# A change to a kernel

A Trainium2 kernel in raw Bass. Each change is traced through the code before it is run; then its result is given, and at the end why.

## The inputs

From the reference program:

~~~python
D_MODEL = 2048
BATCH = 1
SEQ = 512
DEPTH = 1
DEC_BATCH = 8
DEC_SEQ = 16
PAST_LEN = 256
CHUNK = 64
GLA_HEADS = 4
GLA_DK = D_MODEL // 2
GLA_DV = D_MODEL
GLA_DK_HEAD = GLA_DK // GLA_HEADS
GLA_DV_HEAD = GLA_DV // GLA_HEADS
GLA_GATE_RANK = 16
GLA_GATE_NORM = 16.0
CONV_CH = D_MODEL // 2
CONV_WIDTH = 31
PEER_HEADS = 8
PEER_NKEYS = 128
PEER_EXPERTS = PEER_NKEYS * PEER_NKEYS
PEER_DQ = 256
PEER_DQ_HALF = PEER_DQ // 2
PEER_TOPK = 16
PEER_BLOCK = 128
EPS = 1e-6
IN_WIDTHS = (GLA_DK, GLA_DK, GLA_DV, GLA_DV, GLA_GATE_RANK, 2 * CONV_CH, D_MODEL, D_MODEL)
D_IN = GLA_DK * 2 + GLA_DV * 2 + GLA_GATE_RANK + 2 * CONV_CH + 2 * D_MODEL
kernel_name = 'hybrid_gla_conformer_peer_stream_step'
_drawn_inputs = setup_inputs
def setup_inputs(seed: int = 0) -> dict:
    key = jax.random.key(seed)
    ks = jax.random.split(key, 32)
    D = D_MODEL
    L = DEPTH
    def nrm(k, shape, s):
        return jax.random.normal(k, shape, jnp.float32) * s
    return {
        'x_prompt': nrm(ks[0], (BATCH, SEQ, D), 1.0),
        'x_sample': nrm(ks[1], (DEC_BATCH, DEC_SEQ, D), 1.0),
        'state_gla': nrm(ks[2], (L, DEC_BATCH, GLA_HEADS, GLA_DK_HEAD, GLA_DV_HEAD), 0.1),
        'cache_conv': nrm(ks[3], (L, DEC_BATCH, CONV_WIDTH - 1, CONV_CH), 0.5),
        'c_prompt': nrm(ks[4], (BATCH, D), 1.0),
        'c_sample': nrm(ks[5], (DEC_BATCH, D), 1.0),
        'w_ada': nrm(ks[6], (L, D, 6 * D), 0.5 * D ** -0.5),
        'b_ada': nrm(ks[7], (L, 6 * D), 0.02),
        'g_pre_mix': 1.0 + nrm(ks[8], (L, D), 0.02),
        'g_post_mix': 1.0 + nrm(ks[9], (L, D), 0.02),
        'w_in': nrm(ks[10], (L, D, D_IN), D ** -0.5),
        'w_alpha_up': nrm(ks[11], (L, GLA_GATE_RANK, GLA_DK), GLA_GATE_RANK ** -0.5),
        'b_alpha': nrm(ks[12], (L, GLA_DK), 0.1),
        'g_gla_out': 1.0 + nrm(ks[13], (L, GLA_DV_HEAD), 0.02),
        'w_gla_o': nrm(ks[14], (L, GLA_DV, D), GLA_DV ** -0.5),
        'w_dw': nrm(ks[15], (L, CONV_WIDTH, CONV_CH), CONV_WIDTH ** -0.5),
        'b_dw': nrm(ks[16], (L, CONV_CH), 0.02),
        'g_conv_ln': 1.0 + nrm(ks[17], (L, CONV_CH), 0.02),
        'b_conv_ln': nrm(ks[18], (L, CONV_CH), 0.02),
        'w_conv_o': nrm(ks[19], (L, CONV_CH, D), CONV_CH ** -0.5),
        'w_out': nrm(ks[20], (L, D, D), D ** -0.5),
        'g_pre_ffn': 1.0 + nrm(ks[21], (L, D), 0.02),
        'g_post_ffn': 1.0 + nrm(ks[22], (L, D), 0.02),
        'w_pq': nrm(ks[23], (L, D, PEER_HEADS * PEER_DQ), D ** -0.5),
        'k_sub1': nrm(ks[24], (L, PEER_NKEYS, PEER_DQ_HALF), PEER_DQ_HALF ** -0.5),
        'k_sub2': nrm(ks[25], (L, PEER_NKEYS, PEER_DQ_HALF), PEER_DQ_HALF ** -0.5),
        'u_exp': nrm(ks[26], (L, PEER_EXPERTS, D), D ** -0.5),
        'v_exp': nrm(ks[27], (L, PEER_EXPERTS, D), 0.25),
    }
def setup_inputs(seed=0):
    import zlib
    import numpy as np
    out = dict(_drawn_inputs(seed))
    spreads = {}
    factors = {'g_gla_out': 2.719, 'b_conv_ln': 2.904, 'g_post_ffn': 8.0}
    for name, (base, spread) in spreads.items():
        noise = np.random.default_rng([zlib.crc32(name.encode()), seed]).standard_normal(out[name].shape)
        drawn = base * np.exp(spread * noise) if base else spread * noise
        out[name] = __import__('jax').numpy.asarray(drawn.astype(out[name].dtype))
    for name, factor in factors.items():
        out[name] = (out[name] * factor).astype(out[name].dtype)
    return out
~~~

## The kernel

This version passes the check below. Parts that the changes do not touch are left out, as marked.

~~~python
import itertools
from contextlib import ExitStack, contextmanager
import numpy as np
import concourse.bass as bass
from concourse import mybir
F32 = mybir.dt.float32
F32R = mybir.dt.float32r
U32 = mybir.dt.uint32
ALU = mybir.AluOpType
ACT = mybir.ActivationFunctionType
AX = mybir.AxisListType
P = 128
D = 2048
NP_TOK = 512
# ... lines 15 to 17 left out
TT = NTOK // P
TP = NP_TOK // P
# ... lines 20 to 24 left out
DVH = 512
DK = HEADS * DKH
DV = HEADS * DVH
# ... lines 28 to 35 left out
SLOTS = PH * TOPK
# ... lines 37 to 47 left out
K_ID, K_CUMP, K_RESTP, K_CUMS, K_RESTS, K_ONES, K_TRI, K_IOTA = (P * n for n in range(8))
# ... lines 49 to 77 left out
        self.eng, self.sem, self.base, self.n = eng, sem, 0, 0
# ... lines 79 to 85 left out
        self.outer, self.before = (self.base, self.n), self.base + self.n
        self.base, self.n, self.per = i * per + self.before, 0, per
# ... lines 88 to 90 left out
        self.base, self.n = self.before + steps * self.per, 0
# ... lines 92 to 95 left out
def _build(nc, a, stack):
# ... lines 97 to 102 left out
        before = len(stage_sems)
# ... lines 104 to 110 left out
    def sb(st, name, shape, dt=F32):
        return st.enter_context(nc.sbuf_tensor(name, shape, dt))
# ... lines 113 to 120 left out
    d_decay = dram("d_decay", (P, DK // P, 2 * TP + STREAMS))
# ... lines 122 to 137 left out
    ps = stack.enter_context(nc.psum_tensor("ps", [P, 8, NCOL], F32))
    ident = kc[:, K_ID:K_ID + P]
# ... lines 140 to 201 left out
    with stage() as (st, block):
# ... lines 203 to 235 left out
        def _(pool):
# ... lines 237 to 246 left out
            for k in range(KD):
                rows_k = x_t[:, TP, k].rearrange("p (j n) -> p j n", j=STREAMS)
# ... lines 249 to 261 left out
        def _(act):
# ... lines 263 to 265 left out
            def extras(c):
# ... lines 267 to 283 left out
                for k in affine_ks(c):
# ... lines 285 to 287 left out
                    act.activation(x_t[:, 0:TP, k], x_t[:, 0:TP, k], ACT.Identity, scale=mod_t[:, 1, k, 0:1],
# ... lines 289 to 378 left out
        def _(pe):
# ... lines 380 to 384 left out
            for c in range(NA):
# ... lines 386 to 402 left out
                if 0 <= t < TT:
                    pe.wait_ge(x_scaled, t + 1)
                    for g in range(4):
                        if t > 0:
                            pe.wait_ge(xt_taken, 4 * (t - 1) + g + 1)
                        for j in range(4):
                            mm = pe.transpose(ps[:, 4 + g, j * P:(j + 1) * P],
                                              x_rows[:, t, (4 * g + j) * P:(4 * g + j + 1) * P], ident)
# ... lines 411 to 428 left out
    def transpose_group(pe, G, g, src):
        pe.wait_ge(t_taken, G + 1)
        for j in range(4):
            mm = pe.transpose(ps[:, 4 + g, j * P:(j + 1) * P], src[:, j * P:(j + 1) * P], ident)
# ... lines 433 to 463 left out
    with stage() as (st, block):
# ... lines 465 to 469 left out
        decay = sb(st, "decay", [P, QK, 2 * TP + STREAMS])
# ... lines 471 to 563 left out
        def _(pe):
            pe.wait_ge(s_lrs, 2)
            for k in range(KD):
                for n0, n1, bank in ((0, TP, 5), (TP, TT, 6)):
# ... lines 568 to 571 left out
            def small(i, n):
# ... lines 573 to 580 left out
                elif n < NM - 1:
                    t, rest = (n - TT) // 2, (n - TT) % 2
                    pe.wait_ge(la_done, i * TT + (t + 1))
                    at = (K_RESTP if rest else K_CUMP) if t < TP else (K_RESTS if rest else K_CUMS)
                    mm = pe.matmul(small_bank(n), kc[:, at:at + P], la[:, t], start=True, stop=True)
                else:
                    for j in range(QK):
                        for t in range(TT):
                            w, at = (2, K_INDP) if t < TP else (STREAMS, K_INDS)
                            c0 = j * (2 * TP + STREAMS) + 2 * t
# ... lines 591 to 601 left out
            with pe.Fori(0, CT) as i:
                def turn_u(q):
                    if q == 0:
                        pe.wait_ge(s_cin, i * 48 + 48)
                        for t in range(TT):
                            mm = pe.transpose(ps[:, 5 + t // 4, t % 4 * P:t % 4 * P + P], u_in[:, t], ident)
# ... lines 608 to 616 left out
        def _(act):
# ... lines 618 to 625 left out
            def small(i, n):
# ... lines 627 to 643 left out
                else:
                    act.wait_ge(decay_free, i + 1)
                    lk.mark(act.activation(decay[:].rearrange("p j n -> p (j n)"),
                                           src[:, 0:QK * (2 * TP + STREAMS)], ACT.Exp, scale=1.0 / GATE_NORM))
# ... lines 648 to 830 left out
        @block.scalar
        def _(act):
            lk = link(act, "act")
            act.wait_ge(s_lnp, 16)
            for k in range(CT):
                act.wait_ge(s_cent, k + 1)
                if k > 1:
                    act.wait_ge(s_var, k - 1)
                act.activation(sq[:, k % 2], y_all[:, k], ACT.Square).then_inc(s_sq, 1)
            act.wait_ge(s_vs, 1)
            act.activation(rstd, rstd, ACT.Sqrt).then_inc(s_std, 1)
            split_hi(act, c_cv0, 0, acc_base)
            for k in range(CT):
                act.wait_ge(s_norm, k + 1)
                act.activation(y_all[:, k], y_all[:, k], ACT.Silu, scale=lnp[:, 0, k:k + 1],
                               bias=lnp[:, 1, k:k + 1]).then_inc(s_silu, 1)
                act.wait_ge(s_silu, k + 1)
                act.activation(act_hi[:, :, k], y_all[:, k].rearrange("p (t n) -> p t n", t=TT),
                               ACT.Copy).then_inc(s_yhi, 1)
            def gates(i, n):
                g = i * 2 + (g_cv0 + n)
                act.wait_ge(bank_free, g * TT + TT)
                for t in range(TT):
                    act.dma_start(gt[:, t], d_gates[t * P:(t + 1) * P, bass.ds(i * (2 * NCOL) + (D + n * NCOL), NCOL)]
                                  ).then_inc(s_gate, 16)
            def step(i, last):
                c, before = i + c_cv0, (i * 2 + g_cv0) * TT + acc_base
                split_hi(act, c, 1, before)
                gates(i, 0)
                split_hi(act, c, 2, before)
                act.wait_ge(acc_done, before + TT)
                split_hi(act, c, 3, before)
                gates(i, 1)
                if not last:
                    split_hi(act, c + 1, 0, before)
            for i in range(N_CV):
                step(i, i == N_CV - 1)
        @block.vector
        def _(dve):
            lk = link(dve, "dve")
            dve.wait_ge(s_sum, 1)
            for n0, n1, bank in ((0, NP_TOK, 5), (NP_TOK, NTOK, 6)):
                lk.mark(dve.tensor_scalar(mean[:, n0:n1], ps[:, bank, 0:n1 - n0], 1.0 / CC, None, ALU.mult))
            lk.sync()
            for k in range(CT):
                dve.tensor_tensor(y_all[:, k], y_all[:, k], mean, ALU.subtract).then_inc(s_cent, 1)
            dve.wait_ge(s_var, CT)
            for n0, n1, bank in ((0, NP_TOK, 1), (NP_TOK, NTOK, 2)):
                lk.mark(dve.tensor_scalar(rstd[:, n0:n1], ps[:, bank, 0:n1 - n0], 1.0 / CC, EPS, ALU.mult, ALU.add))
            lk.sync()
            dve.sem_inc(s_vs, 1)
            dve.wait_ge(s_std, 1)
            lk.mark(dve.reciprocal(rstd, rstd))
            lk.sync()
            split_lo(dve, c_cv0, 0)
            dve.wait_ge(s_cent, CT)
            for k in range(CT):
                dve.tensor_tensor(y_all[:, k], y_all[:, k], rstd, ALU.mult).then_inc(s_norm, 1)
            for k in range(CT):
                dve.wait_ge(s_yhi, k + 1)
                dve.tensor_tensor(act_lo[:, :, k], y_all[:, k].rearrange("p (t n) -> p t n", t=TT),
                                  act_hi[:, :, k].bitcast(F32), ALU.subtract).then_inc(s_ylo, 1)
            def take(i, n):
                g = i * 2 + (g_cv0 + n)
                dve.wait_ge(s_gate, i * (32 * TT) + (n + 1) * 16 * TT)
                for t in range(TT):
                    dve.wait_ge(acc_done, g * TT + (acc_base + t + 1))
                    dve.wait_ge(ob_free, (i * 2 + n) * TT + (t + 1))
                    dve.tensor_tensor(ob[:, t], ps[:, t], gt[:, t], ALU.mult).then_inc(bank_free, 1)
            for i in range(N_CV):
                split_lo(dve, i + c_cv0, 1)
                split_lo(dve, i + c_cv0, 2)
                take(i, 0)
                split_lo(dve, i + c_cv0, 3)
                if i < N_CV - 1:
                    split_lo(dve, i + c_cv0 + 1, 0)
                take(i, 1)
    ln_scope.close()
    c_o0, g_o0 = c_cv0 + N_CV, g_cv0 + 2 * N_CV
    NU = 2 * TP + STREAMS
# ... lines 911 to 917 stand in the diff
        q_st = sb(st, "q_st", [P, 2, 2, P])
        q_in1 = sb(st, "q_in1", [P, 2, 2, CHUNK])
        q_diag_s = sb(st, "q_diag_s", [P, 2, STREAMS * P])
        k_t = sb(st, "k_t", [P, 2, 2, P])
        att = sb(st, "att", [P, 2, P])
        k_rows = sb(st, "k_rows", [P, 4, DKH])
        state = sb(st, "state_sb", [P, 2, 2, DVH])
        dec = sb(st, "dec", [P, DK // P, NU])
        g_out = sb(st, "g_out", [P, DVH])
        sq = sb(st, "sq", [P, DVH])
        ss = sb(st, "ss3", [P, len(TILES), 4])
        o_sb = sb(st, "o_sb", [P, 2, DVH])
        s0 = nc.alloc_sbuf_tensor_at("s_zero_state", [P, 2 * STREAMS, DVH], F32, offset=split_at)
        s_in = [sem(f"s_in{n}") for n in range(NS)]
        s_gout, s_dec, s_s0 = sem("s_gout"), sem("s_dec"), sem("s_s0")
        s_clear = sem("s_clear")
        tr_ready, tr_taken = sem("tr_ready"), sem("tr_taken")
        at_ready, at_taken = sem("at_ready"), sem("at_taken")
        ds_ready, ds_taken = sem("ds_ready"), sem("ds_taken")
        k_ready, r_ready, o_ready, post_done = sem("k_ready"), sem("r_ready"), sem("o_ready"), sem("post_done")
        s_sq, s_ms, s_sd, s_rs = sem("s_sq"), sem("s_ms"), sem("s_sd"), sem("s_rs")
        ot_ready, ot_hi, ot_lo = sem("ot_ready"), sem("ot_hi"), sem("ot_lo")
        s_sp, s_st = sem("s_sp"), sem("s_st")
        def landed(eng, T):
            eng.wait_ge(s_in[T % NS], 80 * (T // NS + 1))
        def halves_before(T):
            h, t = divmod(T, TT)
            return h * HALVES + 2 * t
        def halves_after(T):
            return halves_before(T) + (2 if T % TT < TP else 2 * STREAMS)
        @block.sync
        def _(sp):
            def load(T):
                h, t = TILES[T]
                if T >= NS:
                    sp.wait_ge(o_ready, T - NS + 1)
                    sp.wait_ge(ds_ready, halves_after(T - NS))
                    sp.wait_ge(post_done, T - NS + 1)
                rows_t = slice(t * P, (t + 1) * P)
                for n, src in enumerate((d_qin, d_kin, d_kout)):
                    sp.dma_start(qk[:, T % NS, n], src[rows_t, h * DKH:(h + 1) * DKH]).then_inc(s_in[T % NS], 16)
                sp.dma_start(vt[:, T % NS], d_v[rows_t, h * DVH:(h + 1) * DVH]).then_inc(s_in[T % NS], 16)
                sp.dma_start(rt[:, T % NS], d_r[rows_t, h * DVH:(h + 1) * DVH]).then_inc(s_in[T % NS], 16)
            sp.dma_start(dec[:], d_decay).then_inc(s_dec, 16)
            load(0)
            sp.dma_start(g_out[:], a["g_gla_out"].broadcast_to([P, DVH])).then_inc(s_gout, 16)
# ... lines 964 to 970 stand in the diff
                        sp.dma_start(s0[:, 2 * j:2 * j + 2, :],
                                     a["state"][j, h * DKH:(h + 1) * DKH, :].rearrange("(k p) n -> p k n", p=P)
                                     ).then_inc(s_s0, 16)
                if T == TP:
                    for q in range(QPC):
                        load_quarter(sp, c_o0, q, rows(a["w_gla_o"], 0, q))
        @block.gpsimd
        def _(pool):
            pool.wait_ge(s_gout, 16)
            def gate_rows(T):
                landed(pool, T)
                pool.tensor_tensor(rt[:, T % NS], rt[:, T % NS], g_out[:], ALU.mult).then_inc(r_ready, 1)
            def mask_rows(T, j):
                h = T // TT
                if j >= 4:
                    pool.wait_ge(ds_ready, halves_before(T) + 2 * (j - 4) + 2)
                pool.tensor_scalar(k_rows[:, j % 4], qk[:, T % NS, 2], kc[:, K_INDS + j:K_INDS + j + 1], None,
                                   ALU.mult).then_inc(k_ready, 1)
            gate_rows(0)
            for T, (h, t) in enumerate(TILES):
                if T + 1 < len(TILES):
                    gate_rows(T + 1)
                if t == TP:
                    if h > 0:
                        pool.wait_ge(ds_ready, halves_after(T - TT))
                    for j in range(4):
                        mask_rows(T, j)
                    pool.wait_ge(ds_taken, halves_before(T))
                    pool.dma_start(a["out_sp"][h * DKH:(h + 1) * DKH, :].rearrange("(k p) n -> p k n", p=P),
                                   state[:, TP % 2]).then_inc(s_sp, 16)
                    for j in range(4, STREAMS):
                        mask_rows(T, j)
                    for j in range(STREAMS):
                        pool.wait_ge(ds_taken, halves_before(T) + 2 * j + 2)
                        pool.dma_start(a["out_ss"][j, h * DKH:(h + 1) * DKH, :].rearrange("(k p) n -> p k n", p=P),
                                       s0[:, 2 * j:2 * j + 2, :]).then_inc(s_st, 16)
            pool.wait_ge(s_sp, 16 * HEADS)
            pool.wait_ge(s_st, 16 * STREAMS * HEADS)
        def diag_s(k):
            return q_diag_s[:, k].rearrange("p (a b) -> p a b", b=ST_TOK)[:, 0:9 * STREAMS - 8:9, :]
        @block.tensor
        def _(pe):
            def turn(T):
                landed(pe, T)
                if T > 0:
                    pe.wait_ge(tr_taken, T)
                for n in range(2):
                    for k in range(2):
                        c0 = (2 * n + k) * P
                        mm = pe.transpose(ps[:, 0, c0:c0 + P], qk[:, T % NS, n, k * P:(k + 1) * P], ident)
                mm.then_inc(tr_ready, 1)
            def weights(T):
                pe.wait_ge(tr_taken, T + 1)
                if T > 0:
                    pe.wait_ge(at_taken, T)
                for k in range(2):
                    mm = pe.matmul(ps[:, 1, 0:P], k_t[:, T % 2, k], q_st[:, T % 2, k] if T % TT < TP else diag_s(k),
                                   start=k == 0, stop=k == 1)
                if T % TT < TP:
                    for k in range(2):
                        mm = pe.matmul(ps[:, 1, P:P + CHUNK], k_t[:, T % 2, k], q_in1[:, T % 2, k],
                                       start=k == 0, stop=k == 1)
                mm.then_inc(at_ready, 1)
            def half(T, n, lhs):
                m = halves_before(T) + n
                if m >= 3:
                    pe.wait_ge(ds_taken, m - 2)
                pe.matmul(ps[:, 4 + m % 3], lhs, vt[:, T % NS], start=True, stop=True).then_inc(ds_ready, 1)
            def inside(T, last):
                pe.wait_ge(at_taken, T + 1)
                if T >= 2:
                    pe.wait_ge(post_done, T - 1)
                mm = pe.matmul(ps[:, 2 + T % 2], att[:, T % 2], vt[:, T % NS], start=True, stop=last)
                if last:
                    mm.then_inc(o_ready, 1)
            def turn_o(T):
                pe.wait_ge(post_done, T + 1)
                if T > 0:
                    pe.wait_ge(ot_lo, T)
                for j in range(4):
                    mm = pe.transpose(ps[:, 7, j * P:(j + 1) * P], o_sb[:, T % 2, j * P:(j + 1) * P], ident)
                mm.then_inc(ot_ready, 1)
            pe.wait_ge(s_clear, 1)
            turn(0)
            weights(0)
            for T, (h, t) in enumerate(TILES):
                if T + 1 < len(TILES):
                    turn(T + 1)
                if t < TP:
                    for k in range(2):
                        half(T, k, qk[:, T % NS, 2, k * P:(k + 1) * P])
                    inside(T, t == 0)
                    weights(T + 1)
                    if t > 0:
                        pe.wait_ge(ds_taken, halves_before(T))
                        for k in range(2):
                            mm = pe.matmul(ps[:, 2 + T % 2], q_st[:, T % 2, k], state[:, t % 2, k], start=False, stop=k == 1)
                        mm.then_inc(o_ready, 1)
                    if T > 0:
                        turn_o(T - 1)
                    continue
                inside(T, False)
                pe.wait_ge(s_s0, 16 * STREAMS * (h + 1))
                for j in range(STREAMS):
                    for k in range(2):
                        mm = pe.matmul(ps[:, 2 + T % 2], q_diag_s[:, k, j * P:(j + 1) * P], s0[:, 2 * j + k], start=False,
                                       stop=2 * j + k == 2 * STREAMS - 1)
                mm.then_inc(o_ready, 1)
                turn_o(T - 1)
                for j in range(STREAMS):
                    pe.wait_ge(k_ready, STREAMS * h + j + 1)
                    for k in range(2):
                        half(T, 2 * j + k, k_rows[:, j % 4, k * P:(k + 1) * P])
                    if j == 3 and T + 1 < len(TILES):
                        weights(T + 1)
            turn_o(len(TILES) - 1)
        @block.scalar
        def _(act):
            def take_turned(T):
                h, t = TILES[T]
                act.wait_ge(tr_ready, T + 1)
                if T >= 2:
                    act.wait_ge(o_ready, T - 1)
                    act.wait_ge(at_ready, T - 1)
                q = ps[:, 0, 0:2 * P].rearrange("p (k n) -> p k n", k=2)
                if t < TP:
                    act.activation(q_st[:, T % 2, :, 0:CHUNK], q[:, :, 0:CHUNK], ACT.Copy)
                    act.activation(q_in1[:, T % 2], q[:, :, CHUNK:P], ACT.Copy)
                    for k in range(2):
                        act.activation(q_st[:, T % 2, k, CHUNK:P], q[:, k, CHUNK:P], ACT.Copy,
                                       scale=dec[:, 2 * h + k, 2 * t:2 * t + 1])
                else:
                    for k in range(2):
                        act.activation(diag_s(k), q[:, k].rearrange("p (c b) -> p c b", b=ST_TOK), ACT.Copy)
                act.activation(k_t[:, T % 2].rearrange("p k n -> p (k n)"), ps[:, 0, 2 * P:4 * P],
                               ACT.Copy).then_inc(tr_taken, 1)
            def keep_turned_o(T):
                h, t = TILES[T]
                act.wait_ge(ot_ready, T + 1)
                act.activation(act_hi[:, t, 4 * h:4 * h + 4].rearrange("p j n -> p (j n)"), ps[:, 7],
                               ACT.Copy).then_inc(ot_hi, 1)
            act.wait_ge(s_dec, 16)
            act.wait_ge(s_clear, 1)
            take_turned(0)
            for T in range(len(TILES)):
                if T + 1 < len(TILES):
                    take_turned(T + 1)
                act.wait_ge(o_ready, T + 1)
                if T > 0:
                    act.wait_ge(s_sq, T)
                act.activation(sq[:], ps[:, 2 + T % 2], ACT.Square, accum_out=ss[:, T, 0:1]).then_inc(s_sq, 1)
                act.wait_ge(s_ms, T + 1)
                act.activation(ss[:, T, 2:3], ss[:, T, 1:2], ACT.Sqrt).then_inc(s_sd, 1)
                if T > 0:
                    keep_turned_o(T - 1)
            keep_turned_o(len(TILES) - 1)
        @block.vector
        def _(dve):
            dve.memset(q_diag_s[:], 0.0).then_inc(s_clear, 1)
            dve.wait_ge(s_dec, 16)
            def mask(T):
                dve.wait_ge(at_ready, T + 1)
                if T >= 2:
                    dve.wait_ge(o_ready, T - 1)
                if T % TT == TP:
                    dve.tensor_tensor(att[:, T % 2], ps[:, 1, 0:P], kc[:, K_CUMS:K_CUMS + P], ALU.mult).then_inc(at_taken, 1)
                else:
                    dve.tensor_tensor(att[0:CHUNK, T % 2], ps[0:CHUNK, 1, 0:P], kc[0:CHUNK, K_TRI:K_TRI + P], ALU.mult)
                    dve.tensor_tensor(att[CHUNK:P, T % 2], ps[CHUNK:P, 1, CHUNK:CHUNK + P], kc[CHUNK:P, K_TRI:K_TRI + P],
                                      ALU.mult).then_inc(at_taken, 1)
            def update(T, n):
                h, t = TILES[T]
                m, k = halves_before(T) + n, n % 2
                got = ps[:, 4 + m % 3]
                dve.wait_ge(ds_ready, m + 1)
                if t == TP:
                    j = n // 2
                    old = new = s0[:, n]
                    scale = dec[:, 2 * h + k, 2 * TP + j:2 * TP + j + 1]
                else:
                    old, new = state[:, t % 2, k], state[:, (t + 1) % 2, k]
                    scale = dec[:, 2 * h + k, 2 * t + 1:2 * t + 2]
                    if t == 1 and h > 0 and k == 0:
                        dve.wait_ge(s_sp, 16 * h)
                    if t >= 2:
                        dve.wait_ge(o_ready, T)
                    if t == 0 and h > 0:
                        dve.wait_ge(o_ready, T - 1)
                if t == 0:
                    dve.tensor_copy(new, got).then_inc(ds_taken, 1)
                else:
                    if t < TP:
                        dve.wait_ge(ds_taken, m - 1)
                    dve.scalar_tensor_tensor(out=new, in0=old, scalar=scale, in1=got, op0=ALU.mult,
                                             op1=ALU.add).then_inc(ds_taken, 1)
            def finish(T):
                dve.wait_ge(s_sq, T + 1)
                dve.tensor_scalar(ss[:, T, 1:2], ss[:, T, 0:1], 1.0 / DVH, EPS, ALU.mult, ALU.add).then_inc(s_ms, 1)
                dve.wait_ge(s_sd, T + 1)
                dve.reciprocal(ss[:, T, 3:4], ss[:, T, 2:3]).then_inc(s_rs, 1)
                dve.wait_ge(s_rs, T + 1)
                dve.wait_ge(r_ready, T + 1)
                if T >= 2:
                    dve.wait_ge(ot_ready, T - 1)
                dve.scalar_tensor_tensor(out=o_sb[:, T % 2], in0=ps[:, 2 + T % 2], scalar=ss[:, T, 3:4],
                                         in1=rt[:, T % NS], op0=ALU.mult, op1=ALU.mult).then_inc(post_done, 1)
            def low_turned_o(T):
                h, t = TILES[T]
                at = act_hi[:, t, 4 * h:4 * h + 4].rearrange("p j n -> p (j n)").bitcast(F32)
                dve.wait_ge(ot_hi, T + 1)
                dve.tensor_tensor(act_lo[:, t, 4 * h:4 * h + 4].rearrange("p j n -> p (j n)"), ps[:, 7], at,
                                  ALU.subtract).then_inc(ot_lo, 1)
            mask(0)
            for T, (h, t) in enumerate(TILES):
                if t < TP:
                    update(T, 0)
                    update(T, 1)
                    mask(T + 1)
                finish(T)
                if T > 0:
                    low_turned_o(T - 1)
                if t == TP:
                    for n in range(2 * STREAMS):
                        update(T, n)
                        if n == 7 and T + 1 < len(TILES):
                            mask(T + 1)
            low_turned_o(len(TILES) - 1)
    def project_stage(name, weight, dst, c0, g0, src=None, G0=0, gated=False, credit=False, then=None, loaded=False):
        n_ch = D // NCOL
        with stage() as (st, block):
            xt = sb(st, name + "_x", [P, 4, NCOL])
            ob = sb(st, name + "_ob", [P, TT, NCOL])
            s_x = [sem(f"{name}_x{g}") for g in range(4)]
            ob_free, s_gate = sem(name + "_obfree"), sem(name + "_gate")
            s_ob = [sem(f"{name}_ob{t}") for t in range(TT)]
            if gated:
                gt = sb(st, name + "_gt", [P, TT, NCOL])
                mt = sb(st, name + "_mt", [P, TT, NCOL])
            @block.sync
            def _(sp):
                for q in range(0 if loaded else QPC):
                    load_quarter(sp, c0, q, rows(weight, 0, q))
                if src is not None:
                    with sp.Fori(0, TT) as t:
                        for g in range(4):
                            sp.wait_ge(t_taken, t * 4 + (G0 + g + 1))
                            sp.dma_start(xt[:, g], src[bass.ds(t * P, P), g * NCOL:(g + 1) * NCOL]).then_inc(s_x[g], 16)
                with sp.Fori(1, n_ch) as i:
                    for q in range(QPC):
                        load_quarter(sp, i + c0, q, rows(weight, i * NCOL, q))
                if then is not None:
                    for q in range(QPC):
                        load_quarter(sp, c0 + n_ch, q, rows(then, 0, q))
            @block.gpsimd
            def _(pool):
                pool.sem_inc(ob_free, TT)
                with pool.Fori(0, n_ch) as i:
                    for t in range(TT):
                        pool.wait_ge(bank_free, (i + g0) * TT + (TT + t + 1))
                        pool.sem_inc(store_gate, 1)
                        pool.dma_start(dst[t * P:(t + 1) * P, bass.ds(i * NCOL, NCOL)], ob[:, t]).then_inc(s_ob[t], 16)
                    for t in range(TT):
                        pool.wait_ge(s_ob[t], i * 16 + 16)
                        pool.sem_inc(ob_free, 1)
            @block.tensor
            def _(pe):
                if src is not None:
                    with pe.Fori(0, TT) as t:
                        for g in range(4):
                            pe.wait_ge(s_x[g], t * 16 + 16)
                            transpose_group(pe, t * 4 + (G0 + g), g, xt[:, g])
                    pe.wait_ge(t_taken, G0 + 4 * TT + 4)
                with pe.Fori(0, n_ch) as i:
                    multiply_chunk(pe, i + c0, i + g0)
            @block.scalar
            def _(act):
                if credit:
                    act.sem_inc(t_taken, 4)
                split_hi(act, c0, 0, acc_base)
                if src is not None:
                    with act.Fori(0, TT) as t:
                        for g in range(4):
                            take_hi(act, t * 4 + (G0 + g), g, t)
                def step(i, last):
                    for q in range(1, QPC):
                        split_hi(act, i + c0, q, (i + g0) * TT + acc_base)
                        if q == 1 and gated:
                            act.wait_ge(bank_free, (i + g0) * TT + TT)
# ... lines 1259 to 1308 left out
    def mid_stage(c_m, g_m, c_p, g_p, G0):
# ... lines 1310 to 1313 left out
        with stage() as (st, block):
# ... lines 1315 to 1369 left out
            def _(pool):
# ... lines 1371 to 1377 left out
                for k in range(KD):
                    rows_k = turned2[:, TP, k].rearrange("p (j n) -> p j n", j=STREAMS)
# ... lines 1380 to 1394 left out
                for i, t in enumerate((TP - 1, TP)):
# ... lines 1396 to 1402 left out
            def _(pe):
# ... lines 1404 to 1410 left out
                for t in range(TT):
                    pe.wait_ge(scaled, t + 1)
                    for g in range(4):
                        if t > 0:
                            pe.wait_ge(nt_taken, 4 * (t - 1) + g + 1)
                        for j in range(4):
                            mm = pe.transpose(ps[:, 4 + g, j * P:(j + 1) * P],
                                              rows2[:, t, (4 * g + j) * P:(4 * g + j + 1) * P], ident)
# ... lines 1419 to 1421 left out
                def turn(n):
# ... lines 1423 to 1426 left out
                    for j in range(4):
                        mm = pe.transpose(ps[:, 5 + 2 * (n % 2), j * P:(j + 1) * P], ob[:, t, j * P:(j + 1) * P], ident)
# ... lines 1429 to 1461 left out
            def _(act):
# ... lines 1463 to 1487 left out
                for k in range(KD):
                    act.activation(turned2[:, 0:TP, k], turned2[:, 0:TP, k], ACT.Identity, scale=m2t[:, 1, k, 0:1],
# ... lines 1490 to 1549 left out
            def _(dve):
# ... lines 1551 to 1554 left out
                for i in range(n_ch):
# ... lines 1556 to 1559 left out
                    for t in range(TT):
                        dve.wait_ge(acc_done, (g_m + i) * TT + (acc_base + t + 1))
                        dve.wait_ge(mo_sq, i * TT + t + 1)
                        dve.tensor_tensor(x2[:, t, i * NCOL:(i + 1) * NCOL], ps[:, t], postc[:, t // TP],
# ... lines 1564 to 1590 left out
                def row_step(i, m):
                    t = TP - 1 + i
# ... lines 1593 to 1654 left out
def route(nc, a, stage, sem, sb, kc, ps, route_sb, area, d_w, lk):
    idx_all, wt_all, top_all, topi_all = route_sb
    ident = kc[:, K_ID:K_ID + P]
# ... lines 1658 to 1676 left out
    with stage() as (st, block):
# ... lines 1678 to 1737 left out
        def _(pe):
            def turn_ids(t):
# ... lines 1740 to 1742 left out
                for n in range(3):
                    src = sel[:, t, n].rearrange("p h k -> p (h k)") if n < 2 else wt_all[:, t * SLOTS:(t + 1) * SLOTS]
                    mm = pe.transpose(ps[:, 5, n * P:(n + 1) * P], src, ident)
# ... lines 1746 to 1907 left out
def experts(nc, a, stage, sem, sb, ps, route_sb, act_hi, act_lo, area, d_post, d_w, d_gw, d_f3, d_x2, d_h2):
# ... lines 1909 to 1911 left out
    NG = len(GT)
    NS = NG * SLOTS
# ... lines 1914 to 1926 left out
    dots, gel, coef = (at_sb(name, [P, NS], F32, offset=area + half + spare + 8 * DEPTH * DN + 4 * NS * n)
# ... lines 1928 to 1937 left out
    def slots_before(n):
        if n <= STEPS:
            return FIRST * n // STEPS
        return FIRST + (NS - FIRST) * (n - STEPS) // NKEY
    with stage() as (st, block):
# ... lines 1943 to 1949 left out
        ss = sb(st, "x_ss", [P, TT, 4])
# ... lines 1951 to 1963 left out
        s_ss, s_ms, s_sd, s_rs, s_f, y_done, s_y = (sem("x_" + n) for n in ("ss", "ms", "sd", "rs", "f", "y", "out"))
# ... lines 1965 to 1968 left out
        def _(sp):
# ... lines 1970 to 2004 left out
            for t in range(RING):
                sp.wait_ge(dotted, NS - RING + t + 1)
                sp.dma_start(x_rows[t], d_x2[t * P:(t + 1) * P, :]).then_inc(x_in[t], 16)
            sp.wait_ge(added, NS - RING + 1)
# ... lines 2009 to 2014 left out
        def _(pool):
# ... lines 2016 to 2024 left out
            for s in range(NS):
                if s + RING < NS:
# ... lines 2027 to 2035 left out
            for s in range(NS - LAG + RING, NS):
# ... lines 2037 to 2077 left out
        def _(act):
# ... lines 2079 to 2139 left out
            act.wait_ge(added, NS)
# ... lines 2141 to 2144 left out
            for i, t in enumerate(order):
                if i > 0:
                    act.wait_ge(s_ss, i)
                act.activation(junk, f_rows[t], ACT.Square, accum_out=ss[:, t, 0:1]).then_inc(s_ss, 1)
            act.wait_ge(s_ms, TT)
            act.activation(ss[:, :, 2], ss[:, :, 1], ACT.Sqrt).then_inc(s_sd, 1)
        @block.vector
        def _(dve):
# ... lines 2153 to 2218 left out
            for s in range(NS - LAG, NS):
                add_slot(s)
            for i, t in enumerate(order):
                dve.wait_ge(s_ss, i + 1)
                dve.tensor_scalar(ss[:, t, 1:2], ss[:, t, 0:1], 1.0 / D, EPS, ALU.mult, ALU.add).then_inc(s_ms, 1)
            dve.wait_ge(s_sd, 1)
            dve.reciprocal(ss[:, :, 3], ss[:, :, 2]).then_inc(s_rs, 1)
            dve.wait_ge(s_rs, 1)
            for i, t in enumerate(order):
                g = 1 if t == TP else 0
                dve.wait_ge(p_in[g], 16 * STREAMS if g else 16)
                dve.scalar_tensor_tensor(out=f_rows[t], in0=f_rows[t], scalar=ss[:, t, 3:4], in1=post[g][:],
# ... lines 2231 to 2234 left out
def layout(inp):
# ... lines 2236 to 2239 left out
    return {
# ... lines 2241 to 2254 left out
        "state": f["state_gla"].reshape(STREAMS, DK, DVH),
# ... lines 2256 to 2260 left out
OUTS = {
    "out_y": (NTOK, D),
    "out_sp": (DK, DVH), "out_cp": (HIST, CC),
    "out_ss": (STREAMS, DK, DVH), "out_cs": (STREAMS, HIST, CC),
}
def kernel(**inputs):
# ... lines 2267 to 2278 left out
    return (got["out_y"][:NP_TOK].reshape(1, NP_TOK, D),
            got["out_y"][NP_TOK:].reshape(STREAMS, ST_TOK, D),
            got["out_sp"].reshape(1, 1, HEADS, DKH, DVH),
            got["out_cp"].reshape(1, 1, HIST, CC),
            got["out_ss"].reshape(1, STREAMS, HEADS, DKH, DVH),
            got["out_cs"].reshape(1, STREAMS, HIST, CC))
~~~

## The check

Each version is built for the chip and then run in the instruction-level simulator with its race detector on. The run must end, and the outputs must be finite and agree with the reference within bounds. A version can fail by a data race, a semaphore race, a deadlock, NaN or inf, wrong values, a read of memory that it has not written, or a refusal by the build. The simulator fills memory that was never written with NaN and refuses most reads of bytes that still belong to an earlier tile.

## Change 1, to the kernel above

~~~diff
--- before.py
+++ after.py
@@ -911,7 +911,7 @@
     TILES = [(h, t) for h in range(HEADS) for t in range(TT)]
     HALVES = 2 * TP + 2 * STREAMS
     with stage() as (st, block):
-        NS = 3
+        NS = 4
         qk = sb(st, "qk", [P, NS, 3, DKH])
         vt = sb(st, "vt", [P, NS, DVH])
         rt = sb(st, "rt", [P, NS, DVH])
@@ -964,7 +964,7 @@
             for T in range(1, len(TILES)):
                 load(T)
                 h, t = TILES[T]
-                if t == 2:
+                if t == TP:
                     if h > 0:
                         sp.wait_ge(s_st, 16 * STREAMS * h)
                     for j in range(STREAMS):
~~~

### Trace

1. Hunk 1 sets `NS` from 3 to 4 in the GLA stage. It touches `qk`, `vt`, `rt`, the `s_in` list, every `T % NS` slot, and the reuse waits in `load`. Hunk 2 moves the eight `s0` loads on the sync queue, with their `s_st` wait, from after `load(5h+2)` to after `load(5h+4)`. It touches `s0` and `s_s0`.

2. Shapes: NTOK is 512+128 = 640, so TT = 5, TP = 4, and there are 20 tiles. `TILES[4]` = (0,4), and `t == TP` occurs at T = 4, 9, 14, 19.

3. Do the slots stay ordered? `load(4)` takes slot 0 after `o_ready` 1, `ds_ready` = halves_after(0) = 2, and `post_done` 1. PE reads of `qk` and `vt` precede these counts, and DVE's read of `rt` is the `post_done` instruction. `load(8)` waits for `halves_after(4)` = 8+16 = 24, which also follows Pool's `mask_rows` reads through `k_ready`. The last, `load(19)`, waits for tile 15. The reuse waits close this.

4. Can two trips of one `s_in` mix? T = 0 and T = 4 share `s_in[0]`, with targets 80 and 160. `load(4)` is issued after PE and Pool both passed `landed(0)`: PE by `o_ready`, Pool by `r_ready` feeding `post_done`. Each target is a full count of five DMAs.

5. Does the later `s0` load deadlock? At h = 0, sync issues `load(4)` (needs tile 0), then `s0` with no `s_st` wait, then four quarters, then `load(5)`. PE at T = 4 runs `turn(5)` and then waits for `s_s0` 128; neither load needs tile 4's output. At h = 1, `load(9)` needs tile 5, and `s_st` 128 needs Pool's stores from T = 4. Those need `ds_taken` through 24, which is head 0 only. `load(10)` follows, so `turn(10)` waits on completed work. T = 19 is alike with `s_st` 384. No cycle.

6. Does the new `s0` load overwrite live data? The `s_st` wait covers Pool's stores, which follow DVE's `ds_taken`, which follows PE's halves. PE issued its `s0` reads earlier in order, and matmuls complete in order. The `s_s0` target 128(h+1) is a full count. Hunk 2 is closed by `sp.wait_ge(s_st, 16 * STREAMS * h)`.

7. Does the extra slot fit? Growth per partition: `qk` 3·256·4 = 3072, `vt` 2048, `rt` 2048; 7168 bytes in all.

8. Stage tensors after the change: qk 12288, vt 8192, rt 8192, q_st 2048, q_in1 1024, q_diag_s 8192, k_t 2048, att 1024, k_rows 4096, state 8192, dec 8·16·4 = 512, g_out 2048, sq 2048, ss 5·4·4·4 = 320, o_sb 4096. Sum 64320; before, 57152.

9. What else must be live beside them? `keep_turned_o` and `low_turned_o` fill `act_hi` and `act_lo` at [t, 4h..4h+3] with 128 columns: 5·16·128·4 = 40960 each, 81920 together. `s0` is 16·512·4 = 32768. `kc` has at least eight 128-column blocks, 4096 bytes, plus the indicator columns.

10. Weights: at T == TP sync loads all QPC quarters of the first `w_gla_o` chunk. No split runs in this stage, so the whole chunk has to sit in SBUF: 2048 rows × 512 fp32 columns is 16·512·4 = 32768 bytes. It cannot share with `s0`, because `s0` is in use at that time, nor with the activations being written. The allocation of this buffer is in left-out lines, but the load forces its size if it keeps fp32.

11. Total: 64320 + 81920 + 32768 + 4096 + 32768 = 215872 bytes. The Trainium skill's SBUF page gives 224 KiB active, less 16 KiB descriptor scratch, so about 208 KiB = 212992 usable. The sum is 2880 bytes over, before the indicator columns or any other persistent tensor. With `NS = 3` it is 208704, which leaves 4288 free; that is consistent with the version that builds.

12. Could something in the sum be aliased? `s0` is the only stage tensor placed by offset, at `split_at`; the others come from the allocator. `act_hi`, `act_lo`, `s0`, the loaded chunk and the stage buffers overlap in lifetime, so aliasing would corrupt the passing version too. The left-out layout is the residual doubt.

13. Weighing: the queue and slot orders close, and the moved `s0` load closes on `s_st`. The space sum exceeds the partition, and this would be met at build time before any instruction runs. The forecast is that the build refuses the kernel for lack of SBUF space.

Verdict before the run: the build refuses it (chance of passing: 14 in 100).

### Result

The version was refused by the build.

~~~text
AssertionError: ran out of SBUF while allocating tensor o_sb (dt.float32[128, 2, 512]); need 4096B, have 992B (base=228352, top=229344)
  line 2276, in kernel: build(nc, a)
  line 95, in build: _build(nc, a, stack)
  line 929, in _build: o_sb = sb(st, "o_sb", [P, 2, DVH])
  line 112, in sb: return st.enter_context(nc.sbuf_tensor(name, shape, dt))
~~~

## Trying a fix

Step 11 found the space fault; its estimate differs from the real limit. With `NS = 4` adding 7168 bytes, `o_sb`, the last printed `sb` call, needs 4096 bytes between base 228352 and top 229344, where 992 remain: 3104 short. Results can reuse `rt`'s slots.

~~~diff
--- before.py
+++ after.py
@@ -927,5 +927,4 @@
         sq = sb(st, "sq", [P, DVH])
         ss = sb(st, "ss3", [P, len(TILES), 4])
-        o_sb = sb(st, "o_sb", [P, 2, DVH])
         s0 = nc.alloc_sbuf_tensor_at("s_zero_state", [P, 2 * STREAMS, DVH], F32, offset=split_at)
         s_in = [sem(f"s_in{n}") for n in range(NS)]
@@ -953,5 +952,5 @@
                     sp.wait_ge(o_ready, T - NS + 1)
                     sp.wait_ge(ds_ready, halves_after(T - NS))
-                    sp.wait_ge(post_done, T - NS + 1)
+                    sp.wait_ge(ot_ready, T - NS + 1)
                 rows_t = slice(t * P, (t + 1) * P)
                 for n, src in enumerate((d_qin, d_kin, d_kout)):
@@ -1049,5 +1048,5 @@
                     pe.wait_ge(ot_lo, T)
                 for j in range(4):
-                    mm = pe.transpose(ps[:, 7, j * P:(j + 1) * P], o_sb[:, T % 2, j * P:(j + 1) * P], ident)
+                    mm = pe.transpose(ps[:, 7, j * P:(j + 1) * P], rt[:, T % NS, j * P:(j + 1) * P], ident)
                 mm.then_inc(ot_ready, 1)
             pe.wait_ge(s_clear, 1)
@@ -1173,5 +1172,5 @@
                 if T >= 2:
                     dve.wait_ge(ot_ready, T - 1)
-                dve.scalar_tensor_tensor(out=o_sb[:, T % 2], in0=ps[:, 2 + T % 2], scalar=ss[:, T, 3:4],
+                dve.scalar_tensor_tensor(out=rt[:, T % NS], in0=ps[:, 2 + T % 2], scalar=ss[:, T, 3:4],
                                          in1=rt[:, T % NS], op0=ALU.mult, op1=ALU.mult).then_inc(post_done, 1)
             def low_turned_o(T):
~~~

Without `o_sb` the allocations end at 228352, below 229344. `finish` overwrites `rt` element for element; `load(T)` now waits until `turn_o(T - 4)` has read the slot, and that count follows `post_done`. PE reaches that transpose in iteration T - 3, which needs tiles only through T - 2, so no cycle appears. The main risks are the in-place operation and a fault that the refusal hid; both look small. Chance of passing: 88 in 100.

The patched version passed the check.

The patched version passed, so the space fault is cured with both hunks kept; it was not run on a chip. The pass confirms the in-place write and new wait together, not either alone. "the last printed `sb` call" holds only for this stage: `project_stage` makes later ones. Reloads of `qk`, `vt` and `rt` now wait for `turn_o`. The remaining `ot_ready, T - 1` wait in `finish` adds no order: `low_turned_o` already supplied it.

## Why change 1 failed

The deciding rule, that an allocation made through `sb` (`nc.sbuf_tensor`) must fit between base and top, comes from the message; the sizes come from the code. With `NS = 3` the base at that line would be 221184 if nothing else changed, and `o_sb` would end at 225280 with 4064 bytes spare. That margin protected the earlier version, and it is smaller than the growth. The moved `s0` load allocates nothing.

On a chip. The build refuses this version, so no program exists and nothing reaches a chip.

The trace in hindsight. The forecast was right. Steps 7, 8 and 11 decided it: the growth and the stage sum of 64320 both recount correctly. Step 11 estimated 2880 bytes over and 4288 free before the change; the message's figures give 3104 and, by subtracting the growth, 4064. The gap is 224 bytes, and step 11 had left the indicator columns and other persistent tensors open. Its 208 KiB limit is not the printed top; the two agree within 32 bytes if the base includes the 16 KiB scratch, which the message does not say. Steps 9, 10 and 12 rested in part on left-out allocations, whose layout the refusal does not show. Steps 3 to 6, on ordering, could not be tested by the refused build. The patched version ran with `NS = 4` and the moved `s0` load and met no race or deadlock, but with `ot_ready` in place of the `post_done` reuse wait of step 3.

To carry over. When a slot count such as `NS` is raised, multiply the added slot over every tensor it sizes and compare that with the space left after the last allocation of the stage, counting the persistent tensors that live beside it.
